# A change to a kernel

A Trainium2 kernel in raw Bass. Each change is traced through the code before it is run; then its result is given, and at the end why.

## The inputs

From the reference program:

~~~python
D_MODEL = 1024
BATCH = 1
SEQ = 128
DEPTH = 2
DEC_BATCH = 1
DEC_SEQ = 512
PAST_LEN = 128
GRID_W = 64
HEAD_DIM = 64
N_GROUPS = 4
GROUP_WIDTH = D_MODEL // N_GROUPS
N_HEADS = GROUP_WIDTH // HEAD_DIM
D_FF = ((8 * D_MODEL // 3 + 255) // 256) * 256
N_MOD = 9
GLA_RANK = 16
GLA_TAU = 16.0
CHUNK = 64
Q_BLOCK = 128
NA_KH = 8
NA_KW = 16
NA_QC = 16
NA_KCB = NA_QC + NA_KW
ROPE_BASE = 10000.0
EPS = 1e-6
SPLIT_SIZES = (GROUP_WIDTH,) * 4 + (2 * GLA_RANK,) + (GROUP_WIDTH,) * 3 + (GROUP_WIDTH,) * 4 + (2 * N_HEADS, 2 * N_HEADS) + (GROUP_WIDTH,) * 4
N_IN = sum(SPLIT_SIZES)
SPLIT_POINTS = tuple(int(s) for s in np.cumsum(SPLIT_SIZES)[:-1])
kernel_name = 'hybrid_diffusion_step'
~~~

The reference program's inputs, by name, type and shape:

~~~text
x_prompt: float32 [1, 128, 1024]
x_sample: float32 [1, 512, 1024]
cache_na_k: float32 [1, 2, 4, 128, 64]
cache_na_v: float32 [1, 2, 4, 128, 64]
state_gla: float32 [1, 2, 2, 4, 64, 64]
state_mlstm_C: float32 [1, 2, 2, 4, 64, 64]
state_mlstm_n: float32 [1, 2, 2, 4, 64]
state_mlstm_m: float32 [1, 2, 2, 4]
state_ret: float32 [1, 2, 2, 4, 64, 64]
c: float32 [1, 1024]
c_ctx: float32 [1024]
w_mod: float32 [2, 1024, 9216]
b_mod: float32 [2, 9216]
norm_w: float32 [2, 6, 1024]
ffn_w1: float32 [2, 2, 1024, 2816]
ffn_w3: float32 [2, 2, 1024, 2816]
ffn_w2: float32 [2, 2, 2816, 1024]
w_in: float32 [2, 1024, 3888]
w_out: float32 [2, 1024, 1024]
gla_w_a2: float32 [2, 2, 16, 256]
gla_b_a: float32 [2, 2, 256]
gla_norm_w: float32 [2, 64]
na_rpb: float32 [2, 4, 15, 31]
mlstm_b_i: float32 [2, 2, 4]
mlstm_b_f: float32 [2, 2, 4]
ret_decay: float32 [2, 2, 4]
ret_norm_w: float32 [2, 64]
~~~

## The kernel

This version passes the check below. Parts that the changes do not touch are left out, as marked.

~~~python
import concourse.bass as bass
from concourse import mybir
from contextlib import ExitStack
FP = mybir.dt.float32
FR = mybir.dt.float32r
ALU = mybir.AluOpType
ACT = mybir.ActivationFunctionType
AXX = mybir.AxisListType.X
P = 128
DM = 1024
KT = DM // P
SEQ, DEC = 128, 512
NTOK = SEQ + DEC
NT = NTOK // P
HALF = NTOK // 2
DEPTH = 2
FF = 2816
FT = FF // P
HD = 64
NH = 4
GW = NH * HD
EPS = 1e-6
BANK = 512
GF_T = FT // 2
SLOTS = 2
SLOT_W = 2 * DM
# ... lines 27 to 31 left out
MOD_U = 3 * KT // 2
U_FFN = (MOD_U, 0, 94)
GRP_U = (GF_T + MOD_U + KT, 0, GF_T + KT)
U_GATES = U_FFN[0] + 2 * GRP_U[0]
U_C = U_GATES + 1
U_A = U_C + 4
U_D = U_A + 4
U_B = U_D + 4
# ... lines 40 to 45 stand in the diff
                  ("anti", 2 * P), ("block", P), ("blockn", SW), ("diff", 2 * P), ("posrow", 2 * P),
                  ("poscol", 2), ("carry", NTOK)):
# ... lines 48 to 50 left out
PARAMS = {}
# ... lines 52 to 54 left out
    PARAMS[_name] = (_at, _w)
    _at += _w
PARAM_W = _at
def build(nc, I, O):
    ctx = ExitStack()
    with ctx:
        def sb(name, words):
            return ctx.enter_context(nc.sbuf_tensor(name, [P, words], FP))
        sems = []
        def sem(name):
            s = ctx.enter_context(nc.semaphore(name))
            sems.append(s)
            return s
        xT = sb("xT", KT * NTOK)[:, :].rearrange("p (k n) -> p k n", k=KT)
        raw = sb("raw", SLOTS * SLOT_W)
        const = sb("const", CONST_W)
        par = sb("par", PARAM_W)
        modS = sb("modS", 9 * KT * 2)[:, :].rearrange("p (m c) -> p m c", c=2)
        gs_all = sb("gs", 3 * KT * 2)[:, :].rearrange("p (s m c) -> p s m c", s=3, c=2)
        gg_all = sb("gg", 3 * KT * 2)[:, :].rearrange("p (s m c) -> p s m c", s=3, c=2)
        cond = sb("cond", KT * 2)[:, :].rearrange("p (m c) -> p m c", c=2)
        mrow = sb("mrow", 256)
        rstd = sb("rstd", NTOK)
        small = sb("small", 256)
        def split_sb(name, words):
# ... lines 80 to 86 stand in the diff
        a2 = nc.alloc_sbuf_tensor_at("hidden", [P, 2, GF_T * NTOK], FR, offset=arena_at)[:, :, :]\
            .rearrange("p s (k n) -> p s k n", k=GF_T)
        ps = ctx.enter_context(nc.psum_tensor("ps", [P, 8 * BANK], FP))
        def C(name, parts=P):
            a, w = CONSTS[name]
            return const[0:parts, a:a + w]
        def W(name, parts=P):
# ... lines 94 to 97 left out
        def tiles(ap, n):
            return ap.rearrange("p (t n) -> p t n", t=n)
        sqb = area(2 * GF_T * NTOK, NTOK)
        yT = tiles(area(ARENA_W - KT * NTOK, KT * NTOK), KT)
# ... lines 102 to 139 left out
        SB = [area(T0 + NTOK * i, NTOK) for i in (0, 1)]
        PT = area(T0 + 1280, NTOK)
        rpb = area(T0 + 1920, NH * 14 * HD)
        ident, ones = C("ident"), C("ones")
        causal = C("causal").rearrange("p (z i) -> p z i", z=2)
        anti = C("anti").rearrange("p (z i) -> p z i", z=2)
# ... lines 146 to 152 stand in the diff
        turn_begun = sem("turn_begun")
# ... lines 154 to 160 stand in the diff
        cat_hi = sem("cat_hi")
        cat_split = sem("cat_split")
# ... lines 163 to 166 left out
        unit_done = sem("unit_done")
        unit_evac = sem("unit_evac")
        par_loaded = sem("par_loaded")
        mod_ready = sem("mod_ready")
        sq_ready = sem("sq_ready")
        ss_done = sem("ss_done")
        rstd_ready = sem("rstd_ready")
        hmul_ready = sem("hmul_ready")
        h_ready = sem("h_ready")
# ... lines 176 to 215 left out
        na_e = sem("na_e")
        na_pt = sem("na_pt")
        na_ptc = sem("na_ptc")
# ... lines 219 to 221 left out
        cond_ready = sem("cond_ready")
        y_out = sem("y_out")
        UD = lambda n: n + 1 + SLOTS
# ... lines 225 to 231 stand in the diff
        Z = lambda g, z: g * 2 + z + 1
        HEADS = [(h // 2, h % 2) for h in range(NH)]
        order = lambda z: (1, 2, 3, 4) if z == 0 else (4, 3, 2, 1)
        def acc(base):
            return ps[:, base:base + 2 * BANK].rearrange("p (a n) -> p a n", a=2)[:, :, 0:HALF]
        def halves(ap):
            return ap.rearrange("p (a n) -> p a n", a=2)
# ... lines 239 to 245 stand in the diff
                sp.dma_start(const[:, :], I["const"]).then_inc(start, 16)
                sp.dma_start(xT, I["x"]).then_inc(start, 16)
                sp.dma_start(cond, I["cond"]).then_inc(start, 16)
                sp.wait_ge(start, 48)
            @block.scalar
            def _(act):
# ... lines 252 to 371 stand in the diff
                                                  k == 0, k == nk - 1)
# ... lines 373 to 402 stand in the diff
                            else:
                                with pe.Fori(0, GF_T // 2) as i:
                                    for u in range(2):
# ... lines 406 to 414 stand in the diff
                    def features(n, x=h2):
                        base = claim(n)
                        w = split_ap(n, KT * 256).rearrange("p s (k m c) -> p s k m c", k=KT, m=2)
                        for m in range(2):
                            last = feature_major(base + 2 * m * BANK, w[:, :, :, m], x)
                        last.then_inc(unit_done, 1)
                    def tokens(n):
                        base = claim(n)
# ... lines 423 to 428 left out
                        last.then_inc(unit_done, 1)
# ... lines 430 to 438 stand in the diff
                        for t in range(NT):
# ... lines 440 to 446 left out
                        def scores(t):
# ... lines 448 to 450 left out
                            if g == G_C:
                                for f, a in HEADS:
                                    row = z * 32 + 2 * f + a
# ... lines 454 to 486 left out
                    def concat(c):
                        pe.wait_ge(fin_ready, c)
                        for f in range(2):
                            for t in range(NT):
# ... lines 491 to 510 stand in the diff
                    tokens(U_C + 2)
                    tokens(U_C + 3)
                    pe.wait_ge(unit_evac, EV(U_C + 3))
# ... lines 514 to 520 left out
                    for z in range(2):
                        for f in range(2):
                            c = 7 * BANK + (z * 2 + f) * NT
                            for a in range(2):
                                row = z * 32 + 2 * f + a
# ... lines 526 to 541 left out
                    pe.wait_ge(unit_evac, EV(U_A + 3))
# ... lines 543 to 582 left out
                    pe.wait_ge(unit_evac, EV(U_B + 2))
# ... lines 584 to 586 left out
                    def na_scores(b):
                        t, h = b // NH, b % NH
                        f, a = HEADS[h]
                        if b >= 2:
                            pe.wait_ge(na_read, b - 1)
                        rows = slice(a * HD, (a + 1) * HD)
                        c = a * 2 * BANK
                        q = FM[rows, f, t * P:(t + 1) * P]
                        if t == 0:
                            last = mm(ps[:, c:c + P], q, FM[rows, 2 + f, 0:P], start=True, stop=True)
                        else:
# ... lines 598 to 612 stand in the diff
                        o = (6 + b % 2) * BANK
                        for j in range(n):
                            v = vb[:, 0, :] if t == 0 else vb[:, 1 + j, :] if j < NT - 1 else vc
                            last = mm(ps[:, o:o + HD], PT[:, j * P:(j + 1) * P], v[:, h * HD:(h + 1) * HD],
# ... lines 617 to 625 stand in the diff
                    pe.wait_ge(cat_split, KT)
                    for q in range(4):
# ... lines 628 to 634 stand in the diff
                    def fn(out, in_, f, **kw):
                        return act.activation(out, in_, f, **kw)
                    def ln_exp():
                        act.preload_act_table_set("natural_log_exp_and_others")
                    def norm(v, n0, per):
                        for k in range(KT):
                            if v % 2 == 0:
                                if v:
                                    act.wait_ge(x_ready, KT * (v // 2 - 1) + k + 1)
                                last = fn(yT[:, k, :], xT[:, k, :], ACT.Square)
# ... lines 645 to 651 stand in the diff
                        act.wait_ge(ss_done, v + 1)
                        fn(halves(rstd[:, :]), acc(0), ACT.Ln, scale=1.0 / DM, bias=eps)
# ... lines 654 to 674 stand in the diff
                            act.wait_ge(na_out, 32)
                            act.wait_ge(st_out, 6 * 16)
                            act.wait_ge(m_out, 16)
                        for grp in range(2):
                            n = U_FFN[s] + grp * GRP_U[s]
                            c = j * FT + grp * GF_T
                            hi = a2[:, 0].rearrange("p k n -> p (k n)")
                            if s == 0:
                                with act.Fori(0, GF_T) as i:
                                    one(n, i, hi[:, bass.ds(i * NTOK, NTOK)], c, 1)
                            else:
                                with act.Fori(0, GF_T // 2) as i:
                                    for u in range(2):
                                        one(n + u, i, hi[:, bass.ds(i * (2 * NTOK) + u * NTOK, NTOK)], c + u, 2)
                                one(n + GF_T - 1, 0, a2[:, 0, GF_T - 1, :], c + GF_T - 1, 0)
# ... lines 690 to 699 left out
                    def head_rstd(c):
# ... lines 701 to 704 left out
                        fn(small[:, 64:84], small[:, 64:84], ACT.Exp, scale=-0.5).then_inc(nrm_out, 1)
# ... lines 706 to 708 left out
                    def state_in(g, z):
# ... lines 710 to 712 left out
                        src = I["st_c"][l, z] if g == G_C else I["st_ad"][l, 0 if g == G_A else 1, z]
                        act.dma_start(Sin[:, order(z)[0], :, 0:w], src).then_inc(init_loaded, 16)
                    def state_out(g, z):
                        w = SW if g == G_C else P
# ... lines 717 to 729 stand in the diff
                    norm(1, U_GATES - KT, 1)
# ... lines 731 to 738 left out
                    act.dma_start(O["mm"][l], small[0:64, 0:1]).then_inc(m_out, 16)
# ... lines 740 to 742 left out
                    fn(GM[0:64, :], GM[0:64, :], ACT.Exp, scale=-1.0).then_inc(gate_exp, 1)
# ... lines 744 to 746 left out
                    fn(small[:, 24:44], ps[:, 7 * BANK:7 * BANK + 20], ACT.Copy).then_inc(gate_cols, 1)
                    for z in range(2):
                        for t in range(NT):
                            act.wait_ge(wl_done, z * NT + t + 1)
                            fn(WL[t % 2], WL[t % 2], ACT.Exp).then_inc(w_ready, 1)
# ... lines 752 to 755 left out
                    act.wait_ge(unit_evac, EV(U_C + 3))
                    fn(Oc, Oc, ACT.Sigmoid).then_inc(act_gate, 1)
                    concat(1)
                    act.dma_start(wa2[64:96, :], I["wa2"][l]).then_inc(wa2_loaded, 16)
# ... lines 760 to 811 left out
                    def probs(b):
                        n = P if b < NH else NTOK
                        act.wait_ge(na_max, b + 1)
                        fn(SB[b % 2][:, 0:n], SB[b % 2][:, 0:n], ACT.Exp, bias=small[:, 176 + b:177 + b],
                           accum_out=small[:, 200 + b:201 + b]).then_inc(na_e, 1)
                    def turned(b):
                        n = P if b < NH else NTOK
                        act.wait_ge(na_pt, b + 1)
# ... lines 820 to 824 left out
                        last.then_inc(na_ptc, 1)
# ... lines 826 to 832 left out
                    for c in range(4):
                        for f in range(2):
                            fn(h2[:, 0, CAT_K[c] + f, :], catP[c][:, f, :], ACT.Copy).then_inc(cat_hi, 1)
# ... lines 836 to 839 left out
                    norm(5, U_ALL - KT, 1)
                @block.vector
# ... lines 842 to 870 stand in the diff
                        V.scalar_tensor_tensor(gg_all[:, s], modS[:, m0 + 2 * KT:m0 + 3 * KT, :],
                                               1.0 if s == 1 else 0.5, g(2 * s + 1), ALU.mult, ALU.mult)
                        V.scalar_tensor_tensor(gs_all[:, s], modS[:, m0 + KT:m0 + 2 * KT, :], 1.0, g(2 * s),
# ... lines 874 to 900 stand in the diff
                        dve.drain()
# ... lines 902 to 906 left out
                    def ffn(s, j):
                        lo, hi = (a2[:, p].rearrange("p k n -> p (k n)") for p in (1, 0))
# ... lines 909 to 918 stand in the diff
                            if grp == 0:
                                last = V.tensor_copy(dst, acc(half(n)))
                            else:
                                last = V.tensor_tensor(dst, dst, acc(half(n)), ALU.add)
                            last.then_inc(unit_evac, 1)
                        y0 = ARENA_W - KT * NTOK
                        for grp in range(2):
                            n = U_FFN[s] + grp * GRP_U[s]
                            c = j * FT + grp * GF_T
                            q = MOD_U * (1 + grp)
                            if s == 0:
                                one(n, 0, slice(0, NTOK), c, 1)
                                mod_rows(n + 1, 0)
                                with dve.Fori(0, GF_T - 1) as i:
                                    mod_cols(n + 1, q, i)
                                    one(n + 2, i, bass.ds(i * NTOK + NTOK, NTOK), c + 1, 1)
                                    mod_rows(n + 3, i)
                                mod_cols(n + 2 * GF_T - 1, q + GF_T - 1)
                                mod_rows(n + 2 * GF_T, 0)
                                mod_cols(n + 2 * GF_T, q + GF_T)
                                n += GF_T + MOD_U
                            else:
                                with dve.Fori(0, GF_T // 2) as i:
                                    for u in range(2):
                                        one(n + u, i, bass.ds(i * (2 * NTOK) + u * NTOK, NTOK), c + u, 2)
                                one(n + GF_T - 1, 0, slice((GF_T - 1) * NTOK, GF_T * NTOK), c + GF_T - 1, 0)
                                n += GF_T
                            with dve.Fori(0, KT // 2) as i:
                                for u in range(2):
                                    down(n + u, i, arena[:, bass.ds(i * (2 * NTOK) + (y0 + u * NTOK), NTOK)], grp)
                    def evac_features(n, dst, scale=None):
                        dve.wait_ge(unit_done, UD(n))
# ... lines 951 to 965 left out
                    def scan_group(g, z, bmask, decay):
# ... lines 967 to 1021 left out
                        def output(t):
                            dve.wait_ge(o_done, R(g, z, t))
                            o = (6 + t % 2) * BANK
                            if g == G_C:
# ... lines 1026 to 1028 left out
                                else:
# ... lines 1030 to 1034 left out
                                    V.tensor_tensor(CT[:, t], CT[:, t], out, ALU.add).then_inc(ot_done, 1)
                            elif z == 0:
                                V.tensor_copy(OT[:, t, :], ps[:, o:o + GW]).then_inc(ot_done, 1)
# ... lines 1038 to 1045 left out
                    def head_norm(c, w, gate, centred):
# ... lines 1047 to 1059 left out
                        V.reduce_sum(small[:, 64:84], sq, axis=AXX).then_inc(nrm_in, 1)
# ... lines 1061 to 1064 left out
                        dve.drain()
                        dve.wait_ge(act_gate, c + 1)
# ... lines 1067 to 1079 stand in the diff
                    mod_cols(MOD_U - 1, MOD_U - 1)
                    dve.drain()
# ... lines 1082 to 1089 left out
                    dve.wait_ge(unit_done, UD(U_GATES))
# ... lines 1091 to 1096 left out
                    V.tensor_scalar(halves(GY[0:64, :]), acc(b0 + 2 * BANK)[0:64], gb[0:64, 1:2], None, ALU.add)\
                        .then_inc(unit_evac, 1)
                    dve.drain()
                    dve.sem_inc(gate_pre, 1)
# ... lines 1101 to 1303 left out
            def _(sp):
                sp.dma_start(O["y"], xT).then_inc(y_out, 16)
                sp.wait_ge(y_out, 16)
# ... lines 1307 to 1389 left out
        rows, cols = slice(a * HD, (a + 1) * HD), slice(a * HD, (a + 1) * HD)
# ... lines 1391 to 1408 left out
    I = {k: nc.dram_tensor("in_" + k, a.shape, FP, kind="ExternalInput").ap() for k, a in arrays.items()}
# ... lines 1410 to 1419 left out
    mm = np.stack([o["mm"][:, 0:NH, 0], o["mm"][:, 32:32 + NH, 0]], 1)[None]
# ... lines 1421 to 1424 left out
~~~

## The check

Each version is built for the chip and then run in the instruction-level simulator with its race detector on. The run must end, and the outputs must be finite and agree with the reference within bounds. A version can fail by a data race, a semaphore race, a deadlock, NaN or inf, wrong values, a read of memory that it has not written, or a refusal by the build. The simulator fills memory that was never written with NaN and refuses most reads of bytes that still belong to an earlier tile. The race detector takes semaphore waits and drains, with what follows from them, as order. Queue order serves between TensorE's matmuls and transposes, except in the row-tile case below; on another engine it does not order a compute instruction's write after an earlier compute instruction's read, whatever the distance. It also counts as data races, when nothing orders them, two engines on one PSUM bank and 32-partition quadrant, reads included; two matmuls from different row tiles of one tiling mode into one bank and quadrant; and two Pool instructions in which different Q7 cores both read or both write the same 16 partitions, the cores being counted from each operand's start partition. A wait on an engine's compute instruction covers its earlier compute instructions. Most reads of SBUF or PSUM bytes last written under another tensor's name are refused, padding included.

## Change 1, to the kernel above

~~~diff
--- before.py
+++ after.py
@@ -40,6 +40,11 @@
 U_OUT = U_B + 3
 U_ALL = U_FFN[2] + 2 * GRP_U[2]
 assert U_OUT + 4 == U_FFN[2] and U_ALL == 132
+MODS = set(range(MOD_U))
+for _g in range(2):
+    _n = U_FFN[0] + _g * GRP_U[0]
+    MODS |= {_n + 2 * _f + 1 for _f in range(GF_T)} | {_n + 2 * GF_T}
+SPLIT = [n for n in range(U_ALL) if n not in MODS]
 CONSTS = {}
 _at = 0
 for _name, _w in (("ident", P), ("ones", P), ("rope", NT * 2 * HD), ("namask", HD), ("causal", 2 * P),
@@ -80,7 +85,6 @@
             return ctx.enter_context(nc.sbuf_tensor(name, [P, 2, words], FR))
         h2 = split_sb("h2", KT * NTOK)[:, :, :].rearrange("p s (k n) -> p s k n", k=KT)
         w_split = [split_sb(f"wsplit{i}", SLOT_W) for i in range(SLOTS)]
-        cond2 = ctx.enter_context(nc.sbuf_tensor("cond2", [P, KT, 4], FR))
         ARENA_W = 20020
         arena_at = -(-nc.sbuf_base // 32) * 32
         arena = sb("arena", ARENA_W)
@@ -146,7 +150,6 @@
         rpb_loaded = sem("rpb_loaded")
         wa2_loaded = sem("wa2_loaded")
         loaded = [sem(f"slot{i}_loaded") for i in range(SLOTS)]
-        whi_done = sem("whi_done")
         pool_hi = sem("pool_hi")
         split_done = sem("split_done")
         mrow_ready = sem("mrow_ready")
@@ -154,7 +157,7 @@
         split_begun = sem("split_begun")
         mtr_done = sem("mtr_done")
         a_hi = sem("a_hi")
-        a_mul = sem("a_mul")
+        a_lo = sem("a_lo")
         acc_add = sem("acc_add")
         acc_ready = sem("acc_ready")
         h_hi = sem("h_hi")
@@ -225,7 +228,7 @@
         EV = lambda n: n + 1 + 2
         slot = lambda n: n % SLOTS
         use = lambda n: 16 * (n // SLOTS + 1)
-        SD = lambda n: n + 1 + 2
+        SD = lambda n: SPLIT.index(n) + 1
         half = lambda n: (n % 2) * 4 * BANK
         G_C, G_A, G_D = 0, 1, 2
         R = lambda g, z, t: (g * 2 + z) * NT + t + 1
@@ -239,7 +242,7 @@
         def slot_ap(n, words):
             return raw[:, slot(n) * SLOT_W:slot(n) * SLOT_W + words]
         def split_ap(n, words):
-            return w_split[slot(n)][:, :, 0:words]
+            return w_split[SPLIT.index(n) % SLOTS][:, :, 0:words]
         with nc.Block() as block:
             @block.sync
             def _(sp):
@@ -252,120 +255,130 @@
                 act.wait_ge(start, 48)
                 act.activation(cond, cond, ACT.Silu).then_inc(cond_ready, 1)
                 act.wait_ge(cond_ready, 1)
-                act.activation(cond2[:, :, 0:2], cond, ACT.Copy).then_inc(cond_ready, 1)
-            @block.vector
-            def _(dve):
-                dve.wait_ge(cond_ready, 2)
-                nc.vector.tensor_tensor(cond2[:, :, 2:4], cond, cond2[:, :, 0:2].bitcast(FP), ALU.subtract)
         with nc.Fori(0, DEPTH) as l:
             with nc.Block() as block:
                 @block.sync
                 def _(sp):
                     sp.dma_start(par[:, :], I["par"][l]).then_inc(par_loaded, 16)
-                    def load(n, i2, words, src):
-                        sp.wait_ge(split_done, i2 * 2 + (n + 1))
+                    def load(n, words, src, i=0, du=2, ds=2):
+                        if n - SLOTS in SPLIT:
+                            sp.wait_ge(split_done, i * ds + SD(n - SLOTS))
+                        else:
+                            sp.wait_ge(unit_done, i * du + UD(n - SLOTS))
                         sp.dma_start(slot_ap(n, words), src).then_inc(loaded[slot(n)], 16)
-                    def up(n, i2, row):
-                        load(n, i2, 2 * DM, I["w13"][l, row])
-                    def mod(n, i2, row):
-                        load(n, i2, KT * 256, I["w_mod"][l, row])
                     with sp.Fori(0, MOD_U // 2) as i:
                         for u in range(2):
-                            mod(u, i, i * 2 + u)
+                            load(u, SLOT_W, I["w_mod"][l, i * 2 + u], i)
                     for s, j in ((0, 0), (2, 1)):
                         for grp in range(2):
                             n = U_FFN[s] + grp * GRP_U[s]
                             f0 = j * FT + grp * GF_T
                             if s == 0:
-                                with sp.Fori(0, GF_T) as i:
-                                    up(n, i, i + f0)
-                                    mod(n + 1, i, i + MOD_U * (1 + grp))
-                                mod(n + 2 * GF_T, 0, MOD_U * (1 + grp) + GF_T)
+                                m0 = MOD_U * (1 + grp)
+                                load(n, SLOT_W, I["w13"][l, f0])
+                                load(n + 1, SLOT_W, I["w_mod"][l, m0])
+                                with sp.Fori(0, GF_T - 1) as i:
+                                    load(n + 2, SLOT_W, I["w13"][l, i + (f0 + 1)], i, ds=1)
+                                    load(n + 3, SLOT_W, I["w_mod"][l, i + (m0 + 1)], i)
+                                load(n + 2 * GF_T, SLOT_W, I["w_mod"][l, m0 + GF_T])
                                 n += GF_T + MOD_U
                             else:
                                 with sp.Fori(0, GF_T // 2) as i:
                                     for u in range(2):
-                                        up(n + u, i, i * 2 + (f0 + u))
-                                up(n + GF_T - 1, 0, f0 + GF_T - 1)
+                                        load(n + u, SLOT_W, I["w13"][l, i * 2 + (f0 + u)], i)
+                                load(n + GF_T - 1, SLOT_W, I["w13"][l, f0 + GF_T - 1])
                                 n += GF_T
-                            with sp.Fori(0, KT // 2) as i:
+                            d0 = (2 * j + grp) * KT
+                            for u in range(2):
+                                load(n + u, GF_T * P, I["w2"][l, d0 + u])
+                            with sp.Fori(0, KT // 2 - 1) as i:
                                 for u in range(2):
-                                    load(n + u, i, GF_T * P, I["w2"][l, i * 2 + ((2 * j + grp) * KT + u)])
+                                    load(n + 2 + u, GF_T * P, I["w2"][l, i * 2 + (d0 + 2 + u)], i)
                         if s == 0:
-                            load(U_GATES, 0, KT * 160, I["w_gates"][l])
+                            load(U_GATES, KT * 160, I["w_gates"][l])
                             for q in range(15):
-                                load(U_C + q, 0, KT * 256, I["w_in"][l, q])
+                                load(U_C + q, SLOT_W, I["w_in"][l, q])
                             for q in range(4):
-                                load(U_OUT + q, 0, KT * 256, I["w_out"][l, q])
+                                load(U_OUT + q, SLOT_W, I["w_out"][l, q])
                 @block.gpsimd
                 def _(pool):
-                    pool.wait_ge(split_done, SD(MOD_U - 1))
-                    def split(n, i2, words):
-                        pool.wait_ge(loaded[slot(n)], i2 * 16 + use(n))
-                        pool.wait_ge(unit_done, i2 * 2 + (n + 1))
+                    def split(n, words, i=0, du=2):
+                        pool.wait_ge(loaded[slot(n)], i * (8 * du) + use(n))
+                        k = SPLIT.index(n)
+                        if k >= SLOTS:
+                            pool.wait_ge(unit_done, i * du + UD(SPLIT[k - SLOTS]))
                         pool.sem_inc(split_begun, 1)
                         w, src = split_ap(n, words), slot_ap(n, words)
                         nc.gpsimd.tensor_scalar(w[:, 0], src, 1.0, 1.0, ALU.mult, ALU.mult).then_inc(pool_hi, 1)
-                        pool.wait_ge(pool_hi, i2 * 2 + (n + 1 - MOD_U))
+                        pool.wait_ge(pool_hi, i * 2 + (k + 1))
                         nc.gpsimd.tensor_tensor(w[:, 1], src, w[:, 0].bitcast(FP), ALU.subtract)\
                             .then_inc(split_done, 1)
                     for s in (0, 2):
+                        step = 2 if s == 0 else 1
                         for grp in range(2):
                             n = U_FFN[s] + grp * GRP_U[s]
-                            ups = GRP_U[s] - KT
-                            with pool.Fori(0, ups // 2) as i:
+                            for u in range(2):
+                                split(n + u * step, SLOT_W)
+                            with pool.Fori(0, (GF_T - 3) // 2) as i:
                                 for u in range(2):
-                                    split(n + u, i, SLOT_W)
-                            split(n + ups - 1, 0, SLOT_W)
-                            n += ups
-                            with pool.Fori(0, KT // 2) as i:
+                                    split(n + (2 + u) * step, SLOT_W, i, 2 * step)
+                            split(n + (GF_T - 1) * step, SLOT_W)
+                            n += GRP_U[s] - KT
+                            for u in range(2):
+                                split(n + u, GF_T * P)
+                            with pool.Fori(0, KT // 2 - 1) as i:
                                 for u in range(2):
-                                    split(n + u, i, GF_T * P)
+                                    split(n + 2 + u, GF_T * P, i)
                         if s == 0:
-                            split(U_GATES, 0, KT * 160)
+                            split(U_GATES, KT * 160)
                             for q in range(19):
-                                split(U_C + q, 0, SLOT_W)
+                                split(U_C + q, SLOT_W)
                 @block.tensor
                 def _(pe):
                     mm = pe.matmul
                     pe.sem_inc(unit_done, SLOTS)
-                    def claim(n, i2=0):
-                        pe.wait_ge(split_done, i2 * 2 + SD(n))
-                        pe.wait_ge(unit_evac, i2 * 2 + (n + 1))
+                    def claim(n, i=0, du=2):
+                        pe.wait_ge(split_done, i * 2 + SD(n))
+                        pe.wait_ge(unit_evac, i * du + (n + 1))
                         return half(n)
                     def three_pass(out, w, x, first, last):
                         mm(out, w[0], x[0], start=first, stop=False)
                         mm(out, w[0], x[1], start=False, stop=False)
                         return mm(out, w[1], x[0], start=False, stop=last)
-                    def mod(n, i2):
-                        base = claim(n, i2)
-                        w = split_ap(n, KT * 256).rearrange("p s (k c) -> p s k c", k=KT)
+                    def mod(n, i=0, du=2):
+                        pe.wait_ge(loaded[slot(n)], i * (8 * du) + use(n))
+                        pe.wait_ge(unit_evac, i * du + (n + 1))
+                        w = tiles(slot_ap(n, SLOT_W), KT)
                         for k in range(KT):
-                            for part in range(2):
-                                last = mm(ps[0:4, base:base + 256], cond2[:, k, :], w[:, part, k, :],
-                                          start=k == 0 and part == 0, stop=k == KT - 1 and part == 1)
+                            last = mm(ps[0:2, half(n):half(n) + 256], cond[:, k, :], w[:, k, :],
+                                      start=k == 0, stop=k == KT - 1)
                         last.then_inc(unit_done, 1)
-                    def mod_turn(n, q, i1=0):
-                        pe.wait_ge(mrow_ready, i1 + (q + 1))
+                    def mod_turn(n, q, i=0):
+                        pe.wait_ge(mrow_ready, i + (q + 1))
                         pe.sem_inc(turn_begun, 1)
                         for m in range(2):
-                            c = half(n) + BANK + 4 * m
-                            last = pe.transpose(ps[:, c:c + 4], mrow[0:4, m * P:(m + 1) * P], ident[0:4, 0:4])
+                            c = half(n) + BANK + 2 * m
+                            last = pe.transpose(ps[:, c:c + 2], mrow[0:2, m * P:(m + 1) * P], ident[0:2, 0:2])
                         last.then_inc(mtr_done, 1)
                     def sums(v, n):
                         pe.wait_ge(unit_evac, EV(n - 1))
-                        pe.wait_ge(acc_ready, v + 1)
-                        for a in range(2):
-                            last = mm(ps[:, a * BANK:a * BANK + HALF], ones, rstd[:, a * HALF:(a + 1) * HALF],
-                                      start=True, stop=True)
+                        if v % 2 == 0:
+                            for k in range(KT):
+                                pe.wait_ge(sq_ready, KT * v + k + 1)
+                                for a in range(2):
+                                    last = mm(ps[:, a * BANK:a * BANK + HALF], ones, yT[:, k, a * HALF:(a + 1) * HALF],
+                                              start=k == 0, stop=k == KT - 1)
+                        else:
+                            pe.wait_ge(acc_ready, v // 2 + 1)
+                            for a in range(2):
+                                last = mm(ps[:, a * BANK:a * BANK + HALF], ones, rstd[:, a * HALF:(a + 1) * HALF],
+                                          start=True, stop=True)
                         last.then_inc(ss_done, 1)
                         pe.wait_ge(rstd_ready, v + 1)
-                    def feature_major(base, w, x, cols=P, between=None, need=None):
+                    def feature_major(base, w, x, cols=P, between=None):
                         nk = w.shape[2]
                         for a in range(2):
                             for k in range(nk):
-                                if need and a == 0:
-                                    need(k)
                                 last = three_pass(ps[0:cols, base + a * BANK:base + a * BANK + HALF],
                                                   (w[:, 0, k, :], w[:, 1, k, :]),
                                                   [x[:, p, k, a * HALF:(a + 1) * HALF] for p in range(2)],
@@ -373,30 +386,46 @@
                             if a == 0 and between:
                                 between()
                         return last
-                    def up(n, i2, between=None, need=None):
-                        base = claim(n, i2)
-                        w = split_ap(n, 2 * DM).rearrange("p s (b k c) -> p s b k c", b=2, k=KT)
-                        feature_major(base, w[:, :, 0], h2, need=need)
+                    def first_products(s, base, blocks):
+                        for k in range(KT):
+                            pe.wait_ge(h_ready, KT * s + k + 1)
+                            for b, w in enumerate(blocks):
+                                for a in range(2):
+                                    c = base + (2 * b + a) * BANK
+                                    last = three_pass(ps[0:w.shape[3], c:c + HALF], (w[:, 0, k, :], w[:, 1, k, :]),
+                                                      [h2[:, p, k, a * HALF:(a + 1) * HALF] for p in range(2)],
+                                                      k == 0, k == KT - 1)
+                        last.then_inc(unit_done, 1)
+                    def up_weights(n):
+                        w = split_ap(n, SLOT_W).rearrange("p s (b k c) -> p s b k c", b=2, k=KT)
+                        return w[:, :, 0], w[:, :, 1]
+                    def up(n, i=0, du=2, between=None):
+                        base = claim(n, i, du)
+                        gate, value = up_weights(n)
+                        feature_major(base, gate, h2)
                         if between:
                             between()
-                        feature_major(base + 2 * BANK, w[:, :, 1], h2).then_inc(unit_done, 1)
-                    def down(n, i2, between=None):
-                        base = claim(n, i2)
+                        feature_major(base + 2 * BANK, value, h2).then_inc(unit_done, 1)
+                    def down(n, i=0, between=None):
+                        base = claim(n, i)
                         w = split_ap(n, GF_T * P).rearrange("p s (f c) -> p s f c", f=GF_T)
                         feature_major(base, w, a2, between=between).then_inc(unit_done, 1)
-                    def ffn(s):
-                        def h_tile(k):
-                            pe.wait_ge(h_ready, KT * s + k + 1)
+                    def ffn(s, j):
                         for grp in range(2):
                             n = U_FFN[s] + grp * GRP_U[s]
                             q = MOD_U * (1 + grp)
-                            up(n, 0, need=None if grp else h_tile)
+                            if grp:
+                                up(n)
+                            else:
+                                first_products(s, claim(n), up_weights(n))
                             if s == 0:
-                                mod(n + 1, 0)
-                                with pe.Fori(0, GF_T - 1) as i:
-                                    up(n + 2, i, lambda: mod_turn(n + 1, q, i))
-                                    mod(n + 3, i)
-                                mod(n + 2 * GF_T, 0)
+                                mod(n + 1)
+                                with pe.Fori(0, GF_T // 2) as i:
+                                    for u in range(2):
+                                        m = n + 1 + 2 * u
+                                        up(m + 1, i, 4, lambda: mod_turn(m, q + u, i * 2))
+                                        mod(m + 2, i, 4)
+                                mod(n + 2 * GF_T)
                                 mod_turn(n + 2 * GF_T - 1, q + GF_T - 1)
                                 n += GF_T + MOD_U
                                 turn = lambda: mod_turn(n - 1, q + GF_T)
@@ -406,9 +435,9 @@
                                         up(n + 1 + u, i)
                                 n += GF_T
                                 turn = None
-                            pe.wait_ge(unit_evac, EV(n - 1) - (s == 0))
-                            down(n, 0, turn)
-                            down(n + 1, 0)
+                            pe.wait_ge(a_lo, 1 + j * FT + (grp + 1) * GF_T)
+                            down(n, between=turn)
+                            down(n + 1)
                             with pe.Fori(0, KT // 2 - 1) as i:
                                 for u in range(2):
                                     down(n + 2 + u, i)
@@ -430,9 +459,7 @@
                     def gates():
                         base = claim(U_GATES)
                         w = split_ap(U_GATES, KT * 160).rearrange("p s (k c) -> p s k c", k=KT)
-                        feature_major(base, w[:, :, :, 0:96], h2, 96)
-                        feature_major(base + 2 * BANK, w[:, :, :, 96:160], h2, 64)\
-                            .then_inc(unit_done, 1)
+                        first_products(1, base, (w[:, :, :, 0:96], w[:, :, :, 96:160]))
                     def tr(col, src, rows=P):
                         return pe.transpose(ps[:, col:col + rows], src, ident[0:rows, 0:rows])
                     def scan_group(g, z, k2, q2, qi, kt, v, vw):
@@ -491,20 +518,18 @@
                                 last = tr((f * NT + t) * P, OT[:, t, f * P:(f + 1) * P])
                         last.then_inc(cat_t, 1)
                         pe.wait_ge(cat_done, c)
-                    mod(0, 0)
-                    mod(1, 0)
+                    mod(0)
+                    mod(1)
                     mod_turn(0, 0)
                     with pe.Fori(0, MOD_U // 2 - 1) as i:
-                        mod(2, i)
-                        mod_turn(1, 1, i * 2)
-                        mod(3, i)
-                        mod_turn(2, 2, i * 2)
+                        for u in range(2):
+                            mod(2 + u, i)
+                            mod_turn(1 + u, 1 + u, i * 2)
                     mod_turn(MOD_U - 1, MOD_U - 1)
                     sums(0, U_FFN[0])
-                    ffn(0)
+                    ffn(0, 0)
                     sums(1, U_GATES)
                     sums(2, U_GATES)
-                    pe.wait_ge(h_ready, KT * 2)
                     gates()
                     features(U_C)
                     features(U_C + 1)
@@ -598,15 +623,16 @@
                             mm(ps[:, c:c + DEC], q, FM[rows, 2 + f, P:NTOK], start=True, stop=True)
                             last = mm(ps[:, c + BANK:c + BANK + P], q, kc[rows, f, :], start=True, stop=True)
                         last.then_inc(na_s, 1)
+                    def na_turn(b):
+                        pe.wait_ge(na_e, b + 1)
+                        if b:
+                            pe.wait_ge(na_ptc, b)
+                        for j in range(1 if b < NH else NT):
+                            last = tr(4 * BANK + j * P, SB[b % 2][:, j * P:(j + 1) * P])
+                        last.then_inc(na_pt, 1)
                     def na_values(b):
                         t, h = b // NH, b % NH
                         n = 1 if t == 0 else NT
-                        pe.wait_ge(na_e, b + 1)
-                        if b:
-                            pe.wait_ge(na_ptc, b)
-                        for j in range(n):
-                            last = tr(4 * BANK + j * P, SB[b % 2][:, j * P:(j + 1) * P])
-                        last.then_inc(na_pt, 1)
                         pe.wait_ge(na_ptc, b + 1)
                         if b >= 2:
                             pe.wait_ge(na_oc, b - 1)
@@ -617,9 +643,11 @@
                                       start=j == 0, stop=j == n - 1)
                         last.then_inc(na_o, 1)
                     na_scores(0)
+                    na_scores(1)
                     for b in range(NT * NH):
-                        if b + 1 < NT * NH:
-                            na_scores(b + 1)
+                        na_turn(b)
+                        if b + 2 < NT * NH:
+                            na_scores(b + 2)
                         na_values(b)
                     pe.wait_ge(na_oc, NT * NH)
                     concat(4)
@@ -628,7 +656,7 @@
                         features(U_OUT + q)
                     sums(3, U_FFN[2])
                     sums(4, U_FFN[2])
-                    ffn(2)
+                    ffn(2, 1)
                     sums(5, U_ALL)
                 @block.scalar
                 def _(act):
@@ -645,7 +673,7 @@
                             else:
                                 act.wait_ge(unit_evac, EV(n0 + k // per))
                                 if k:
-                                    act.wait_ge(acc_add, KT * v + k)
+                                    act.wait_ge(acc_add, KT * (v // 2) + k)
                                 last = fn(sqb, yT[:, k, :], ACT.Square)
                             last.then_inc(sq_ready, 1)
                         ln_exp()
@@ -654,21 +682,18 @@
                         act.drain()
                         fn(rstd[:, :], rstd[:, :], ACT.Exp, scale=-0.5).then_inc(rstd_ready, 1)
                     def modulate(s):
-                        act.wait_ge(mod_ready, s + 1)
                         for k in range(KT):
                             act.wait_ge(hmul_ready, KT * s + k + 1)
                             for c, cols in enumerate((slice(0, SEQ), slice(SEQ, NTOK))):
-                                fn(yT[:, k, cols], yT[:, k, cols], ACT.Identity,
-                                   bias=modS[:, 3 * KT * s + k, c:c + 1], scale=gs_all[:, s, k, c:c + 1])
-                            act.drain()
-                            fn(h2[:, 0, k, :], yT[:, k, :], ACT.Copy).then_inc(h_hi, 1)
+                                last = fn(h2[:, 0, k, cols], yT[:, k, cols], ACT.Identity,
+                                          bias=modS[:, 3 * KT * s + k, c:c + 1])
+                            last.then_inc(h_hi, 1)
                     def ffn(s, j):
                         def one(n, i2, f, count, per):
-                            if per != 1:
-                                act.wait_ge(unit_evac, i2 * 2 + EV(n - 1))
+                            act.wait_ge(a_lo, i2 * per + (count + 1))
                             act.wait_ge(unit_done, i2 * 2 + UD(n))
                             fn(halves(rstd[:, :]), acc(half(n)), ACT.Silu).then_inc(silu_done, 1)
-                            act.wait_ge(a_mul, i2 * per + (count + 1))
+                            act.wait_ge(unit_evac, i2 * 2 + EV(n))
                             fn(f, rstd[:, :], ACT.Copy).then_inc(a_hi, 1)
                         act.preload_act_table_set("silu_and_others")
                         if s:
@@ -717,13 +742,6 @@
                         act.wait_ge(t_done, R(g, z, 0))
                         act.dma_start((O["mc"], O["gla"], O["ret"])[g][l, z], Tst[:, 0, :, 0:w]).then_inc(st_out, 16)
                     eps = small[:, 255:256]
-                    def mod_hi(n, i2):
-                        act.wait_ge(loaded[slot(n)], i2 * 16 + use(n))
-                        act.wait_ge(unit_done, i2 * 2 + (n + 1))
-                        fn(split_ap(n, SLOT_W)[:, 0], slot_ap(n, SLOT_W), ACT.Copy).then_inc(whi_done, 1)
-                    with act.Fori(0, MOD_U // 2) as i:
-                        for u in range(2):
-                            mod_hi(u, i)
                     norm(0, 0, 1)
                     modulate(0)
                     ffn(0, 0)
@@ -842,29 +860,21 @@
                 def _(dve):
                     V = nc.vector
                     dve.sem_inc(unit_evac, 2)
-                    dve.sem_inc(split_done, 2)
+                    dve.sem_inc(a_lo, 1)
                     V.memset(small[:, 0:255], 0.0)
                     V.memset(small[:, 255:256], EPS)
                     dve.wait_ge(par_loaded, 16)
                     bmod = W("bmod")
                     normw = tiles(W("normw"), 6)
-                    def mod_lo(n, i2):
-                        dve.wait_ge(whi_done, i2 * 2 + (n + 1))
-                        w = split_ap(n, SLOT_W)
-                        V.tensor_tensor(w[:, 1], slot_ap(n, SLOT_W), w[:, 0].bitcast(FP), ALU.subtract)\
-                            .then_inc(split_done, 1)
                     def mod_rows(n, i2):
                         dve.wait_ge(unit_done, i2 * 2 + UD(n))
-                        V.tensor_copy(mrow[0:4, :], ps[0:4, half(n):half(n) + 256]).then_inc(mrow_ready, 1)
+                        V.tensor_copy(mrow[0:2, :], ps[0:2, half(n):half(n) + 256]).then_inc(mrow_ready, 1)
                     def mod_cols(n, q, i1=0):
                         dve.wait_ge(mtr_done, i1 + (q + 1))
                         m = i1 * 2 + 2 * q
-                        t = tiles(ps[:, half(n) + BANK:half(n) + BANK + 8], 2)
-                        out = modS[:, bass.ds(m, 2), :]
-                        V.tensor_tensor(out, t[:, :, 0:2], par[:, bass.ds(m + PARAMS["bmod"][0], 2)]
-                                        .unsqueeze(2).to_broadcast([P, 2, 2]), ALU.add)
-                        dve.drain()
-                        V.tensor_tensor(out, out, t[:, :, 2:4], ALU.add).then_inc(unit_evac, 1)
+                        V.tensor_tensor(modS[:, bass.ds(m, 2), :], tiles(ps[:, half(n) + BANK:half(n) + BANK + 4], 2),
+                                        par[:, bass.ds(m + PARAMS["bmod"][0], 2)]
+                                        .unsqueeze(2).to_broadcast([P, 2, 2]), ALU.add).then_inc(unit_evac, 1)
                     def mod_scales(s):
                         m0 = 3 * KT * s
                         g = lambda i: normw[:, i, :].unsqueeze(2).to_broadcast([P, KT, 2])
@@ -874,27 +884,35 @@
                                                ALU.add, ALU.mult).then_inc(mod_ready, 1)
                     def sum_squares(v):
                         for k in range(KT):
-                            dve.wait_ge(sq_ready, KT * v + k + 1)
-                            sq = sqb if v % 2 else yT[:, k, :]
+                            dve.wait_ge(sq_ready, KT * (2 * v + 1) + k + 1)
                             if k == 0:
-                                last = V.tensor_copy(rstd[:, :], sq)
+                                last = V.tensor_copy(rstd[:, :], sqb)
                             else:
                                 dve.wait_ge(acc_add, KT * v + k)
-                                last = V.tensor_tensor(rstd[:, :], rstd[:, :], sq, ALU.add)
+                                last = V.tensor_tensor(rstd[:, :], rstd[:, :], sqb, ALU.add)
                             last.then_inc(acc_add, 1)
                         dve.wait_ge(acc_add, KT * (v + 1))
                         dve.sem_inc(acc_ready, 1)
                     def norm_in(s):
-                        sum_squares(2 * s)
                         dve.wait_ge(rstd_ready, 2 * s + 1)
-                        for k in range(KT):
-                            V.tensor_tensor(yT[:, k, :], xT[:, k, :], rstd[:, :], ALU.mult).then_inc(hmul_ready, 1)
-                        for k in range(KT):
-                            dve.wait_ge(h_hi, KT * s + k + 1)
-                            V.tensor_tensor(h2[:, 1, k, :], yT[:, k, :], h2[:, 0, k, :].bitcast(FP), ALU.subtract)\
-                                .then_inc(h_ready, 1)
+                        parts = tuple(enumerate((slice(0, SEQ), slice(SEQ, NTOK))))
+                        for k in range(KT + 2):
+                            if k < KT:
+                                for c, cols in parts:
+                                    last = V.scalar_tensor_tensor(yT[:, k, cols], xT[:, k, cols],
+                                                                  gs_all[:, s, k, c:c + 1], rstd[:, cols],
+                                                                  ALU.mult, ALU.mult)
+                                last.then_inc(hmul_ready, 1)
+                            if k >= 2:
+                                m = k - 2
+                                dve.wait_ge(h_hi, KT * s + m + 1)
+                                for c, cols in parts:
+                                    last = V.scalar_tensor_tensor(h2[:, 1, m, cols], yT[:, m, cols],
+                                                                  modS[:, 3 * KT * s + m, c:c + 1],
+                                                                  h2[:, 0, m, cols].bitcast(FP), ALU.add, ALU.subtract)
+                                last.then_inc(h_ready, 1)
                     def norm_out(s):
-                        sum_squares(2 * s + 1)
+                        sum_squares(s)
                         dve.wait_ge(rstd_ready, 2 * s + 2)
                         for k in range(KT):
                             V.tensor_tensor(yT[:, k, :], yT[:, k, :], rstd[:, :], ALU.mult)
@@ -909,10 +927,10 @@
                         def one(n, i2, at, count, per):
                             dve.wait_ge(silu_done, i2 * per + (count + 1))
                             V.tensor_tensor(halves(rstd[:, :]), halves(rstd[:, :]), acc(half(n) + 2 * BANK), ALU.mult)\
-                                .then_inc(a_mul, 1)
+                                .then_inc(unit_evac, 1)
                             dve.wait_ge(a_hi, i2 * per + (count + 1))
                             V.tensor_tensor(lo[:, at], rstd[:, :], hi[:, at].bitcast(FP), ALU.subtract)\
-                                .then_inc(unit_evac, 1)
+                                .then_inc(a_lo, 1)
                         def down(n, i2, dst, grp):
                             dve.wait_ge(unit_done, i2 * 2 + UD(n))
                             dst = dst.rearrange("p (a n) -> p a n", a=2)
@@ -1067,13 +1085,10 @@
                         V.tensor_tensor(OTh, OTh, gate.rearrange("p (a e) -> p a e", e=HD), ALU.mult)\
                             .then_inc(fin_ready, 1)
                     Tq = area(T0, 1280).rearrange("p (a e) -> p a e", e=HD)
-                    mod_lo(0, 0)
-                    mod_lo(1, 0)
                     mod_rows(0, 0)
                     with dve.Fori(0, MOD_U // 2 - 1) as i:
                         for u in range(2):
                             mod_cols(u, u, i * 2)
-                            mod_lo(2 + u, i)
                             mod_rows(1 + u, i)
                     mod_cols(MOD_U - 2, MOD_U - 2)
                     mod_rows(MOD_U - 1, 0)
~~~

### Trace

1. Hunks in order.
- `MODS`/`SPLIT`: mod units are no longer split.
- `cond2`, `whi_done` removed; `a_mul` becomes `a_lo`.
- `SD` and `split_ap` index by position in `SPLIT`.
- Prologue: the `cond2` copy and subtract go.
- SP `load` waits on `split_done` or `unit_done`; loops peeled.
- Pool `split`: new counts, first wait removed.
- PE `mod` reads `raw` and `cond` in fp32 into `ps[0:2]`; `mod_turn` two wide; `sums` reads `yT` for even v; `first_products`; `ffn` waits `a_lo`; `gates`; `na_turn`, `na_scores` two ahead.
- ACT: `acc_add` count, `modulate` writes `h2` directly, `one` waits, `mod_hi` removed.
- DVE: seeds, `mod_rows`/`mod_cols`, `sum_squares`, `norm_in`, `one` signals, `mod_lo` removed.

2. Units. MOD_U=12, GF_T=11, GRP_U[0]=31, U_GATES=74. MODS holds 0..11, then 13,15..33,34, then 44,46..64,65: 36 units. SPLIT begins 12,14..32 (index 0..10), 35..42 (11..18), 43,45..63 (19..29), 66... UD(n)=n+3 needs one seed besides `pe.sem_inc(unit_done, SLOTS)`; that line is left out and unchanged.

3. SP `load`. Is the raw slot free?
- Mod loop: `unit_done >= 2i+UD(u-2)`; unit 2 needs 3=UD(0), the PE read of slot 0.
- load(12) waits UD(10), load(13) waits UD(11).
- Loop: unit 14+2i waits `split_done >= i+1`, the split of 12+2i; i=9 gives 10=SD(30). Unit 15+2i waits UD(13)+2i.
- load(34) waits SD(32)=11; load(35) UD(33); load(36) UD(34); unit 37 SD(35)=12, step 2.
- Group 1: load(43) SD(41), load(44) SD(42); load(66) UD(64), load(67) UD(65).
- s=2: unit 94+u, SD consecutive, step 2.
Each wait names the last reader of that slot.

4. Pool. s=0 loop, du=4: unit 16+2u+4i; `use` grows by 32 per four units, matching `i*(8*du)`. For i=3,u=1 the unit is 30, use=256 and use(18)+96=160+96=256. It waits UD(SPLIT[k-2])+4i, the PE's last read of that `w_split` half; `pool_hi` 2i+k+1. split(35) waits UD(30), split(36) UD(32), split(37) UD(35). Units 12 and 14 (k<2) have no `unit_done` wait; earlier readers belong to the previous layer's block, whose exit lines are left out. Does split(12) overlap a `raw` reader? load(12) waited UD(10). Closed by `loaded`.

5. PE parity. `split_ap(m+1)` in the loop: m+1=14+2u+4i, index 1+u+2i, parity fixed per u, as in pool (16→0, 18→1, 14→1). `claim`: `split_done >= 2i+SD`, `unit_evac >= 4i+n+1`=EV(unit-2). Loop covers ups 14..32, mods 15..33, turns q+u+2i=12..21; `mod_turn(33, 22)` and turn(34, 23) follow. `half` is unchanged by a stride of 4. Down loop: unit 37+u+2i, index 13+u+2i; consistent.

6. `mod` operands: `cond[:, k, :]` is [128,2] fp32 stationary, `w[:, k, :]` [128,256] fp32 moving, output 256 columns in one bank. `raw` is written under its own name by the DMA. `cond` comes from the prologue Silu, in an earlier block. fp32 matmuls already stand in `sums`; the tensor engine page of the Trainium skill lists fp32 only as losing fast weight load. Transposes write [128,2] fp32 at columns +BANK, +BANK+2; `mod_cols` reads four columns as [2,2]. Shapes agree.

7. PSUM around mod units. Prologue order: mod0, mod1, turn0, mod2, turn1, mod3... mod2 waits `unit_evac>=3`=EV(0), from `mod_cols(0)`, after turn0: no cycle. mod_rows(1) overwrites `mrow` after `mod_cols(0)` waited `mtr_done`. In FFN, EV(12) now fires at the multiply, which follows Silu's read through `silu_done`; both readers of half(12) are done. mod(34) waits EV(32); DVE reaches `one(32)` after `mod_cols(31)`, whose turn lies inside up(32). Then mod_rows(33), turn(33), mod_cols(33), mod_rows(34). down(35) claims EV(33), half 1; turn(34) writes bank 1 after `mrow_ready`. `unit_evac` order stays 12,13,14...

8. FFN `rstd` handshake. Seed `a_lo`=1. Tile c: Silu waits `a_lo>=c+1`, the subtract of tile c-1, which followed `a_hi`. The Copy waits `unit_evac >= 2i+EV(n)`: unit 12+2i for s=0, n+u+2i for s=2. PE waits `a_lo >= 1+11`=12 before downs. Are `a2` overwrites in group 1 ordered after the downs? Silu waits UD(43), covering earlier matmuls. First Silu against `norm_in`'s reads of `rstd`: UD(12) follows all eight `h_ready`. Does `a_lo>=1` race? It is met by the seed alone until later increments that depend on the Silu.

9. Even norms. `sq_ready` counts 8 per v; PE waits 8v+k+1. `sums` accumulates banks 0 and 1 separately, `start=k==0` each. `norm_in` overwrites `yT` after `rstd_ready`, behind `ss_done`. ACT's Ln writes `rstd` after `ss_done`. For v=2, earlier `rstd` readers are `norm_out`; the Squares wait `x_ready` up to 8, behind those. For v=0 the Squares need no wait within the block. `sums(0,12)` waits EV(11). Odd norms: `acc_add` now 8 per odd v; ACT 8(v//2)+k, DVE 8s+k, `acc_ready` s+1. Consistent. `sum_squares` first copy into `rstd` for s=0: previous accessor is the last `a_lo` subtract on DVE; `sq_ready` follows EV of a down, itself after PE's `a_lo` wait.

10. Removed wait: `act.wait_ge(mod_ready, s + 1)`. Formerly ACT read `gs_all` and `modS` behind it. Now DVE reads `gs_all[:, s, k, c:c+1]` in `norm_in` with only `dve.wait_ge(rstd_ready, 2*s+1)` before it. The writer is `mod_scales` on DVE, ending `.then_inc(mod_ready, 1)`. Is the write ordered before the read? The printed main line is `mod_cols(11)`, `dve.drain()`, then left-out lines; that drain orders `modS` before `mod_scales`, which reads it, so it precedes the `gs_all` write. `rstd_ready` for v=0 comes from ACT after `ss_done`, from PE after EV(11) and `sq_ready`; none of these lies after `mod_scales(0)`. No printed line waits on `mod_ready` any more in the new `norm_in`. The VectorE page of the Trainium skill warns that a same-engine read after write, a per-partition scalar in particular, needs a semaphore; the check takes only waits and drains as order. Lines 874 onward are printed: `mod_scales` ends at the increment with no drain. Lines 1082 to 1089, which call `mod_scales` and `norm_in`, are left out, and the diff leaves them unchanged. On the printed lines the read is unordered. ACT's `modS` read is covered by `hmul_ready`, a later DVE instruction.

11. Values. hi = round(y+b) written as float32r by Identity; lo = (y+b)-hi. Both read `yT` after `hmul_ready`/`h_hi`. Sum is exact. `first_products` uses four banks, one group each; `w.shape[3]` is 128, 96 or 64. `h_ready` 8s+k+1 replaces the `KT*2` wait.

12. Attention. `na_scores(b+2)` waits `na_read>=b+1` and shares banks with b by `a`=h%2... HEADS gives a=b%2; scores(0) and (1) use separate row tiles and banks 0, 2. The producer of `na_read` for b precedes `na_e` b, so no cycle on PE. DVE's order around `SB[b%2]` is left out and unchanged.

13. Weighing. Slot, split and FFN counts close. The open access is DVE's read of `gs_all[:, 0]` in `norm_in(0)` after `mod_scales(0)`, with the `mod_ready` wait gone and no printed drain; it is met in the first layer on every schedule, since the detector judges by order, not timing. An unseen drain in the caller could close it, and the fp32 operands could be refused earlier, neither shown. The forecast is a data race.

Verdict before the run: it fails with a data race (chance of passing: 42 in 100).

### Result

The version failed with a data race.

~~~text
RaceCondition: Single-core race (core 0)
READ(gs) without proper synchronization with prior op WRITE(gs) which is DVE instruction #28, but this READ is only synchronized with DVE instructions through #26.
Prior Instruction I-7748 : DVE TensorScalarPtr out=[dt.float32@gs_set:[[48, 128], [1, 16]]] in=[dt.float32@modS_set+16:[[144, 128], [1, 16]], 1, dt.float32@par_set+72:[[779, 128], [1, 8], [0, 2]]] op0=AluOpType.add reverse0=False op1=AluOpType.mult reverse1=False apply_transpose=False is_tensor_scalar_addr=False is_scalar_tensor_tensor=True is_tensor_tensor_scan=False negate_second_output=False  update:S[mod_ready]++1
Current Instruction I-7750 : DVE TensorScalarPtr wait:S[rstd_ready]>=1 out=[dt.float32@arena_set+14900:[[20020, 128], [1, 128]]] in=[dt.float32@xT_set:[[5120, 128], [1, 128]], dt.float32@gs_set:[[48, 128], [1, 1]], dt.float32@rstd_set:[[640, 128], [1, 128]]] op0=AluOpType.mult reverse0=False op1=AluOpType.mult reverse1=False apply_transpose=False is_tensor_scalar_addr=False is_scalar_tensor_tensor=True is_tensor_tensor_scan=False negate_second_output=False 
~~~

## Trying a fix

Step 10 found this fault. The WRITE(gs), DVE instruction #28 updating `mod_ready`, is the last operation of `mod_scales(0)`. I-7750, whose only wait is `rstd_ready>=1`, is the first `gs_all` read in `norm_in(0)` and is ordered only through #26. DVE must wait for `mod_ready`.

~~~diff
--- before.py
+++ after.py
@@ -895,4 +895,5 @@
                         dve.sem_inc(acc_ready, 1)
                     def norm_in(s):
+                        dve.wait_ge(mod_ready, s + 1)
                         dve.wait_ge(rstd_ready, 2 * s + 1)
                         parts = tuple(enumerate((slice(0, SEQ), slice(SEQ, NTOK))))
~~~

The count `s + 1` is the one ACT used, so it needs no new increment. The wait orders the `gs_all` read, earlier `modS` and `gg_all` writes, and hence later readers. A deadlock is unlikely: the old ACT wait already required `mod_scales(s)` before `norm_in(s)` could end. The fp32 `mod` matmuls built, but the FFN counts, `first_products` and the attention order may hide a second fault. Those counts close on the printed lines, so passing is likelier. Chance of passing: 79 in 100.

The patched version passed the check.

The run confirms that the added wait removes the race and that the check finds no second fault; the patched version was not run on a chip. The patch cures the fault and keeps all of the change. DVE waits for its own `mod_scales(s)`, whose results it needs. The calls of `mod_scales` and `norm_in`, and the read of `gg_all` in `norm_out`, stand in left-out lines; a read of `gg_all` after `norm_in(s)` is covered by the same wait, and the printed code shows no other place to mend.

## Why change 1 failed

In the kernel before the change, `act.wait_ge(mod_ready, s + 1)` in `modulate` protected the read of `gs_all`, and `norm_in` did not touch `gs`. The rule comes from the check and from the Trainium skill page "VectorE: DVE Perf Modes": a same-engine read after write needs a semaphore wait or, for the check, a drain, and queue order does not supply it.

That page measured stale per-partition scalars in the directly following DVE op when no semaphore stood between the two. Here `rstd_ready` comes only after sixteen matmuls and ScalarE's Ln and Exp that follow EV(11), so timing may hide the fault on a chip (not run), but nothing orders the read after the write.

The trace in hindsight. Step 10 decided it. It found the dropped wait and the new reader, and followed the remaining signal back to EV(11). Its doubt that the left-out caller might drain is settled by the message, where order reaches only #26.

One statement is false and one is not shown. Step 2 says that UD(n)=n+3 needs a further, left-out seed, but `pe.sem_inc(unit_done, SLOTS)` gives 2 and units 0 to n add n+1, which is n+3 already. Step 11 says "Sum is exact", but hi and lo are both written as float32r, and nothing printed gives how many bits that keeps; the pass shows only outputs within the bounds.

The patched version differs from the failing one by one wait, so its pass settles, for the check, the fp32 `mod` operands (steps 6, 13). It likewise settles the left-out block exit (step 4) and attention order (step 12), on which those steps rested.

To carry over. When a change moves a read from one engine onto the engine that wrote the data and deletes the old reader's wait, check that a wait from which the write's completion follows, or a drain after the write, now stands before the new read. On VectorE, program order does not order a read after a write.
